# A change to a kernel

A Trainium2 kernel in raw Bass. Each change is traced through the code before it is run; then its result is given, and at the end why.

## The inputs

From the reference program:

~~~python
D_MODEL = 1024
BATCH = 1
SEQ = 256
DEPTH = 2
DEC_BATCH = 8
DEC_SEQ = 4
PAST_LEN = 2048
PAGE_SIZE = 128
W_A = D_MODEL // 2
CONV_A = 3
W_B = D_MODEL // 2
POOL_WINDOWS = (2, 4, 8, 16)
N_POOL_GROUPS = len(POOL_WINDOWS)
POOL_GROUP = W_B // N_POOL_GROUPS
POOL_BUF = max(POOL_WINDOWS) - 1
W_C = D_MODEL
LRU_HEADS = 8
LRU_HEAD_DIM = W_C // LRU_HEADS
CONV_C = 4
LRU_C = 8.0
W_D = D_MODEL // 2
CONV_D = 31
N_BRANCH = 4
IN_A = 3 * W_A
IN_B = W_B
IN_C = 2 * W_C
IN_D = 2 * W_D
IN_G = N_BRANCH * D_MODEL
OFF_B = IN_A
OFF_C = OFF_B + IN_B
OFF_D = OFF_C + IN_C
OFF_G = OFF_D + IN_D
IN_TOTAL = OFF_G + IN_G
PEER_HEADS = 8
N_KEYS = 128
N_EXPERTS = N_KEYS * N_KEYS
KEY_DIM = 128
PEER_TOPK = 16
PEER_BLOCK = 256
EPS = 1e-6
kernel_name = 'hybrid_conv_pool_rglru_conformer_peer_step'
~~~

The reference program's inputs, by name, type and shape:

~~~text
x_prompt: float32 [1, 256, 1024]
x_sample: float32 [8, 4, 1024]
state_conv_a: float32 [2, 8, 2, 512]
state_pool: float32 [2, 8, 15, 512]
state_conv_c: float32 [2, 8, 3, 1024]
state_lru_h: float32 [2, 8, 1024]
state_conv_d: float32 [2, 8, 30, 512]
norm1_g: float32 [2, 1024]
w_in: float32 [2, 1024, 9216]
b_gate: float32 [2, 4096]
conv_a_w: float32 [2, 3, 512]
pool_w: float32 [2, 4, 128, 128]
pool_scale: float32 [2, 512]
conv_c_w: float32 [2, 4, 1024]
conv_c_b: float32 [2, 1024]
lru_wa: float32 [2, 8, 128, 128]
lru_ba: float32 [2, 1024]
lru_wi: float32 [2, 8, 128, 128]
lru_bi: float32 [2, 1024]
lru_lambda: float32 [2, 1024]
conv_d_w: float32 [2, 31, 512]
conv_d_b: float32 [2, 512]
ln_d_g: float32 [2, 512]
ln_d_b: float32 [2, 512]
w_pa: float32 [2, 512, 1024]
w_pb: float32 [2, 512, 1024]
w_pc: float32 [2, 1024, 1024]
w_pd: float32 [2, 512, 1024]
w_out: float32 [2, 1024, 1024]
norm2_g: float32 [2, 1024]
peer_wq: float32 [2, 1024, 2048]
peer_keys: float32 [2, 8, 2, 128, 128]
peer_u: float32 [2, 16384, 1024]
peer_v: float32 [2, 16384, 1024]
final_g: float32 [1024]
~~~

## The kernel

This version passes the check below. Parts that the changes do not touch are left out, as marked.

~~~python
from contextlib import ExitStack
import concourse.bass as bass
from concourse import mybir
F32 = mybir.dt.float32
F32R = mybir.dt.float32r
U32 = mybir.dt.uint32
ALU = mybir.AluOpType
ACT = mybir.ActivationFunctionType
AX = mybir.AxisListType
P = 128
DM = 1024
KC = DM // P
TP, NB, TS = 256, 8, 4
T = TP + NB * TS
DEPTH = 2
EPS = 1e-6
RING = 4
# ... lines 18 to 25 left out
HEADS, TOPK, NKEYS = 8, 16, 128
# ... lines 27 to 39 left out
_n = 0
for _name, _w in PARAMS:
    PCOL[_name] = _n
    _n += _w
NPAR = _n
SECTIONS = [("B", 1, (8, 8, 8, 8)), ("C", 4, (8, 8, 8, 8)), ("S", 1, (4, 8, 4, 4)), ("D", 2, (8, 8, 8, 8)),
# ... lines 46 to 53 stand in the diff
for _name, _groups, _w in SECTIONS:
    FIRST[_name] = _n
    _n += _groups
FIRST["U"], GROUPS["U"] = FIRST["U"] - 1, 32
TOTAL = RING * _n
def group(name, g):
    return g + FIRST[name]
def number(name, g, s):
    return RING * group(name, g) + s
EVAC = {"B": 0, "C": 4, "D": 20, "A": 28, "XB": 40, "XC": 48, "XA": 56, "DG": 64, "OUT": 72, "WQ": 80, "U": 80}
BRANCHES = {"XB": (1, 0), "XC": (2, 1), "XA": (0, 2), "DG": (3, 3)}
UTAIL = 18
UGATED = UTAIL + 1
BATCHES = T // 4
GGROUPS = 3
UREST = UGATED + GGROUPS
BEFORE, DURING = RING * UGATED, RING * GGROUPS
# ... lines 71 to 81 stand in the diff
        self.eng, self.sem, self.n, self.var = eng, sem, 0, 0
    def did(self, ins):
        ins.then_inc(self.sem, 1)
        self.n += 1
    def settle(self):
        self.eng.wait_ge(self.sem, self.n + self.var)
# ... lines 88 to 91 left out
    def loop(self, count, body, per):
        before = self.n
        with self.eng.Fori(0, count) as i:
            self.var = i * per
            body(i)
            assert self.n == before + per, (self.n - before, per)
        self.var = 0
        self.n = before + per * count
def build(nc, w_first, x_in, params_in, final_in, pool_first, ext_in, h0_in, w_in, w_pool, w_lru, w_ab, w_c, w_d, w_out,
          w_q, w_keys, w_u, w_v, x_keep, y_out, ext_out, h_out):
    with ExitStack() as ctx:
# ... lines 103 to 107 left out
        def place(name, offset, shape, dt=F32):
            n = 1
            for d in shape:
                n *= d
            assert offset + n <= words, name
            return nc.alloc_sbuf_tensor_at(name, [P] + list(shape), dt, offset=start + 4 * offset)
        o_x = (NKEYS + DURING) * T
# ... lines 115 to 117 left out
        raw = [place(f"raw{s}", o_w + s * DM, [KC, P]) for s in range(RING)]
        w_high = [place(f"w_high{s}", o_w + 4 * DM + s * 512, [4, P], F32R) for s in range(RING)]
# ... lines 120 to 156 left out
        def over(name, slot, c, dt=F32, skip=0):
            return place(name, offs[slot] + skip * T, [c, T], dt)[:, :, :]
# ... lines 159 to 163 left out
        wins = [place(f"win{i}", offs["d_gate"] + i * 512, [row("b")])[:, :] for i in range(2)]
# ... lines 165 to 173 left out
                "d": (over("yd_high", "d_val", CA, F32R), over("yd_low", "d_gate", CA, F32R)),
                "merged": (over("merged_high", "xconv", KC, F32R), over("merged_low", "yg", KC, F32R)),
                "x": (xh[:, :, :], xl[:, :, :])}
        stat = place("stat", o_stat, [2, T])
        h_last = place("h_last", o_stat + 2 * T, [CC, 1 + NB])
        h0 = place("h0", o_stat + 2 * T + 72, [CC, NB])
# ... lines 180 to 186 stand in the diff
        o_r = UTAIL * RING * T
        s_all = place("s_all", o_r, [TILES, HC * NKEYS])
        eq = place("eq", o_r + 6144, [HK * TOPK])[:, :]
        s_work = eq.rearrange("p (c i) -> p c i", c=HC)
        cand = place("cand", o_r + 8192, [HEADS, 256])
        vals = place("vals", o_r + 10240, [HC, TOPK])
        idxs = place("idxs", o_r + 10496, [HC, TOPK], U32)
        idxf = place("idxf", o_r + 10752, [HC, TOPK])
        best = place("best", o_r + 11008, [HEADS, TOPK])
        pos = place("pos", o_r + 11136, [HEADS, TOPK], U32)
        posab = place("posab", o_r + 11264, [2, HK], U32)
# ... lines 198 to 205 stand in the diff
        setup_loaded, setup_made = sem("setup_loaded"), sem("setup_made")
        landed = [sem(f"landed{s}") for s in range(RING)]
        gates_free, lru_a = sem("gates_free"), sem("lru_a")
        high_done, low_done = sem("high_done"), sem("low_done")
        half_done = sem("half_done")
        evacuated = sem("evacuated")
        x_raw, x_high, x_saved, x_loaded = (sem(n) for n in ("x_raw", "x_high", "x_saved", "x_loaded"))
        q_low_out = sem("q_low_out")
        q_high_out, c_high_out, c_low_out = (sem(n) for n in ("q_high_out", "c_high_out", "c_low_out"))
# ... lines 215 to 221 left out
        chunk_merged, x_ready = sem("chunk_merged"), sem("x_ready")
# ... lines 223 to 230 left out
        first_sem, last_sem = landed[0], route_step
# ... lines 232 to 247 left out
        def norm_square(act, c):
            nc.scalar.activation(sq[:, c, :], x[:, c, :], ACT.Square).then_inc(squared, 1)
        def norm_sum(pe, n, first, end):
            for k in range(first, end):
                pe.wait_ge(squared, KC * n + k + 1)
                last = nc.tensor.matmul(bank[4][:, 0:T], ones[:, :], sq[:, k, :], start=(k == 0), stop=(k == KC - 1))
            return last
# ... lines 255 to 270 left out
        def norm_high(act, n):
            for k in range(KC):
                act.wait_ge(x_raw, KC * n + k + 1)
                nc.scalar.activation(xh[:, k, :], xnf[:, k, :], ACT.Copy).then_inc(x_high, 1)
        def load_next(sp, after, s):
            sp.dma_start(raw[s][:, :, :], w_first[after, s].rearrange("p (k m) -> p k m", k=KC))\
              .then_inc(first_in if s < 2 else rest_in, 16)
# ... lines 278 to 280 left out
        def next_low_parts(pool):
            for s in range(2):
                for half in range(2):
                    slot = 2 * s + half
                    pool.wait_ge(next_high, slot + 1)
                    nc.gpsimd.tensor_tensor(w_low[slot][:, :, :], raw[s][:, 4 * half:4 * half + 4, :],
                                            w_high[slot][:, :, :].bitcast(F32), ALU.subtract).then_inc(next_low, 1)
            pool.wait_ge(next_low, 4)
        with nc.Block() as block:
            @block.sync
            def _(sp):
                sp.dma_start(x[:, :, :], x_in.rearrange("p (k t) -> p k t", k=KC)).then_inc(x_here, 16)
                sp.dma_start(par[:, :], params_in[0]).then_inc(par_in, 16)
                for s in range(RING):
                    load_next(sp, 0, s)
                sp.dma_start(final_g[:, :], final_in).then_inc(setup_loaded, 16)
                sp.dma_start(first_cnt[:, :, :], pool_first).then_inc(setup_loaded, 16)
                sp.wait_ge(setup_loaded, 32)
            @block.scalar
            def _(act):
# ... lines 301 to 305 left out
                act.wait_ge(first_in, 32)
# ... lines 307 to 310 left out
            def _(pe):
                pe.wait_ge(setup_made, 1)
                norm_sum(pe, 0, 0, KC).then_inc(sums, 1)
# ... lines 314 to 337 left out
        with nc.Fori(0, DEPTH) as layer:
            with nc.Block() as block:
                @block.sync
                def _(sp):
                    def load(name, g, s, src):
                        sp.wait_ge(low_done, 2 * number(name, g, s) - 2 * RING + 2)
                        width = WIDTH[name][s]
                        sp.dma_start(raw[s][:, 0:width, :], src.rearrange("p (k m) -> p k m", k=width))\
                          .then_inc(landed[s], 16)
                    sp.wait_ge(first_in, 32 * layer + 32)
                    sp.wait_ge(rest_in, 32 * layer + 32)
                    for s in range(RING):
                        nc.sync.sem_inc(landed[s], 16)
# ... lines 351 to 354 left out
                    sp.dma_start(h0[:, :, :], h0_in[layer]).then_inc(ext_loaded, 16)
# ... lines 356 to 362 left out
                    with sp.Fori(0, 5) as g:
                        for s in range(RING):
                            load("D", g, s, w_in[layer, 4 * g + (20 + s)])
                    for name, w in (("XB", w_ab[layer, 1]), ("XC", w_c[layer]), ("XA", w_ab[layer, 0])):
                        with sp.Fori(0, 4) as g:
                            for s in range(0, RING, 2):
                                load(name, g, s, w_in[layer, 2 * g + (40 + KC * BRANCHES[name][0] + s // 2)])
                                load(name, g, s + 1, w[2 * g + s // 2])
                    with sp.Fori(0, 2) as g:
                        for s in range(RING):
                            load("DG", g, s, w_in[layer, 4 * g + (40 + KC * BRANCHES["DG"][0] + s)])
                    with sp.Fori(0, 2) as g:
                        for s in range(RING):
                            load("DP", g, s, w_d[layer, 4 * g + s])
                    with sp.Fori(0, 2) as g:
                        for s in range(RING):
                            load("OUT", g, s, w_out[layer, 4 * g + s])
                    with sp.Fori(0, 4) as g:
                        for s in range(RING):
                            load("WQ", g, s, w_q[layer, 4 * g + s])
                    for s in range(RING):
                        load("U0", 0, s, w_u[layer, s])
                    for s in range(RING):
                        load("KEYS", 0, s, w_keys[layer, s])
# ... lines 387 to 401 stand in the diff
                        load_next(sp, layer + 1, s)
                @block.gpsimd
                def _(pool):
                    for m in "abcd":
                        last = nc.gpsimd.memset(ext[m][:, :, 0:PAD[m]], 0.0)
                    last.then_inc(padded, 1)
                    def low(grp, s, width=8):
                        for half in range(width // 4):
                            n = 2 if width == 4 else 1
                            pool.wait_ge(high_done, 8 * grp + (2 * s + half + n))
                            slot = 2 * (s % 2) + half
                            nc.gpsimd.tensor_tensor(w_low[slot][:, :, :], raw[s][:, 4 * half:4 * half + 4, :],
                                                    w_high[slot][:, :, :].bitcast(F32), ALU.subtract)\
                              .then_inc(low_done, n)
                    def full_groups(first, count):
                        with pool.Fori(0, count) as g:
                            for s in range(RING):
                                low(g + first, s)
                    def narrow_group(name, g):
                        for s in range(RING):
                            low(group(name, g), s, WIDTH[name][s])
# ... lines 423 to 433 left out
                    full_groups(FIRST["U"] + 1, UGATED - 1)
# ... lines 435 to 443 left out
                    for s in range(2):
                        low(group("U", UGATED), s)
                    odd_onehot(1)
                    for m in range(DURING):
                        grp, s = group("U", UGATED) + (m + 2) // RING, (m + 2) % RING
                        for half in range(2):
                            pool.wait_ge(high_done, 8 * grp + (2 * s + half + 1))
                            slot = 2 * (s % 2) + half
                            nc.gpsimd.tensor_tensor(w_low[slot][:, :, :], raw[s][:, 4 * half:4 * half + 4, :],
                                                    w_high[slot][:, :, :].bitcast(F32), ALU.subtract)\
                              .then_inc(low_done, 1)
                            for b in range(HALF_BATCHES * half, HALF_BATCHES * (half + 1)):
                                k = TILE_BATCHES * m + b + 2
                                if b % 2 and k < BATCHES:
# ... lines 458 to 464 stand in the diff
                    res = [bank[s][:, 0:T] for s in range(8)]
                    def product(out, high, low, moving, start, stop):
                        m_high, m_low = moving
                        nc.tensor.matmul(out, high, m_high, start=start, stop=False)
                        nc.tensor.matmul(out, high, m_low, start=False, stop=False)
                        return nc.tensor.matmul(out, low, m_high, start=False, stop=stop)
                    def halves(name, g, s):
                        width = WIDTH[name][s]
                        for half in range(width // 4):
                            n = 2 if width == 4 else 1
                            pe.wait_ge(low_done, 2 * number(name, g, s) + (half + n))
                            slot = 2 * (s % 2) + half
                            yield 4 * half, w_high[slot], w_low[slot], n
                    def tile(name, g, s, out, src, evac=True, first=None):
# ... lines 479 to 481 left out
                        elif evac and name != "B":
                            pe.wait_ge(evacuated, RING * g + (EVAC[name] + s - RING + 1))
                        width = WIDTH[name][s]
                        high, low = pair[src]
                        for k0, wh, wl, n in halves(name, g, s):
                            for k in range(4):
                                if first is not None:
                                    pe.wait_ge(first[0], first[1] + k0 + k + 1)
                                last = product(out, wh[:, k, :], wl[:, k, :], (high[:, k0 + k, :], low[:, k0 + k, :]),
                                               k0 + k == 0, k0 + k == width - 1)
                            last.then_inc(half_done, n)
                    def first_pair(name, n):
                        high, low = pair["x"]
                        for (k0, wh0, wl0, _), (_, wh1, wl1, _) in zip(halves(name, 0, 0), halves(name, 0, 1)):
                            for k in range(4):
                                pe.wait_ge(normed, KC * n + k0 + k + 1)
                                for s, wh, wl in ((0, wh0, wl0), (1, wh1, wl1)):
                                    last = product(res[s], wh[:, k, :], wl[:, k, :], (high[:, k0 + k, :], low[:, k0 + k, :]),
                                                   k0 + k == 0, k0 + k == KC - 1)
                                    if k == 3 and (s == 0 or k0 > 0):
                                        last.then_inc(half_done, 1 + s)
# ... lines 503 to 509 left out
                    for s, src in enumerate(("p_b", "xconv", "xconv", "xconv")):
                        pe.wait_ge(pooled if s == 0 else c_conv, 1)
                        high, low = pair[src]
                        for k0, wh, wl, count in halves("S", 0, s):
                            k0 += 4 * (s == 3)
                            for k in range(4):
# ... lines 516 to 520 left out
                                last.then_inc(*((extra_done, 1) if k < 3 else (half_done, count)))
# ... lines 522 to 526 left out
                            tile("A", g, s, res[s], "x")
                    def branch(name, src):
                        turn = BRANCHES[name][1]
                        pe.wait_ge(y_ready, turn + 1)
                        with pe.Fori(0, GROUPS[name]) as g:
                            for s in range(0, RING, 2):
                                pe.wait_ge(evacuated, 2 * g + (EVAC[name] + s // 2 - 1))
# ... lines 534 to 540 left out
                    pe.wait_ge(evacuated, EVAC["DG"])
# ... lines 542 to 566 left out
                    norm_sum(pe, 0, 6, KC).then_inc(sums, 1)
                    pe.wait_ge(evacuated, EVAC["WQ"])
# ... lines 569 to 578 left out
                    for s in range(RING):
                        for _, wh, wl, count in halves("KEYS", 0, s):
                            for tt in range(TILES):
# ... lines 582 to 589 left out
                                last.then_inc(*((scores_done, 1) if tt < TILES - 1 else (half_done, count)))
                    def u_group(g):
                        for s in range(RING):
                            tile("U", g, s, res[s], "x")
# ... lines 594 to 602 left out
                    def gates_of(k):
# ... lines 604 to 609 left out
                        for t in range(4):
                            last = nc.tensor.matmul(bank[4 + b][:, t * P:(t + 1) * P], one1[b][:, t, :],
# ... lines 612 to 614 left out
                    for m in range(DURING):
                        g, s = UGATED + m // RING, m % RING
                        pe.wait_ge(evacuated, RING * g + (EVAC["U"] + s - RING + 1))
                        for k0, wh, wl, n in halves("U", g, s):
                            for k in range(4):
                                last = product(res[s], wh[:, k, :], wl[:, k, :], (xh[:, k0 + k, :], xl[:, k0 + k, :]),
                                               k0 + k == 0, k0 + k == KC - 1)
                            last.then_inc(half_done, n)
                            for b in range(HALF_BATCHES):
                                gates_of(TILE_BATCHES * m + HALF_BATCHES * (k0 // 4) + b)
# ... lines 625 to 673 stand in the diff
                    A = nc.scalar.activation
                    def split(grp, s, width=8):
                        act.wait_ge(landed[s], 16 * grp + 16)
                        for half in range(width // 4):
                            act.wait_ge(half_done, 8 * grp + (2 * s + half - 3))
                            A(w_high[2 * (s % 2) + half][:, :, :], raw[s][:, 4 * half:4 * half + 4, :], ACT.Copy)\
                                .then_inc(high_done, 2 if width == 4 else 1)
                    def ahead(name, g, s, following=(8, 8)):
                        if s < 2:
                            split(group(name, g), s + 2, WIDTH[name][s + 2])
                        else:
                            split(group(name, g) + 1, s - 2, following[s - 2])
                    def step(name, g, s, out, func=ACT.Copy, following=(8, 8), signal=evacuated, **kw):
                        ahead(name, g, s, following)
                        act.wait_ge(half_done, 2 * number(name, g, s) + 2)
                        A(out, bank[s][:, 0:T], func, **kw).then_inc(signal, 1)
                    nc.scalar.sem_inc(high_done, 4)
                    norm_high(act, 0)
                    act.wait_ge(ext_loaded, 16 * 5)
                    def into_ext(m, name, g, s, c):
                        ahead(name, g, s)
                        act.wait_ge(half_done, 2 * number(name, g, s) + 2)
                        A(prompt_of(ext[m], m, c), bank[s][:, 0:TP], ACT.Copy)
                        A(samples_of(ext[m], m, c), by_seq(bank[s][:, 0:T]), ACT.Copy).then_inc(evacuated, 1)
                    for s in range(RING):
                        into_ext("b", "B", 0, s, s)
                    for g in range(2):
                        for s in range(RING):
                            into_ext("c", "C", g, s, 4 * g + s)
                        if g == 0:
                            act.wait_ge(softplus_arg, 1)
                            A(lru[:, 1, :], lru[:, 0, :], ACT.Exp, scale=-1.0).then_inc(softplus_exp, 1)
# ... lines 706 to 710 left out
                    for s in range(RING):
                        for half in range(WIDTH["S"][s] // 4):
                            for k in range(4):
                                if k < 3:
                                    act.wait_ge(extra_done, n - n // 4 + 1)
                                else:
                                    act.wait_ge(half_done, 2 * number("S", 0, s) + (half + 1 if WIDTH["S"][s] == 8 else 2))
# ... lines 718 to 735 left out
                    for s in range(RING):
                        step("D", 0, s, d_val[:, s, :])
                        for c in (2 * s, 2 * s + 1):
                            A(aa[:, c, :], rg[:, c, :], ACT.Exp, scale=lru[:, 6, c:c + 1]).then_inc(lru_a, 1)
# ... lines 740 to 745 left out
                    for g in range(3):
                        for s in range(RING):
                            step("A", g, s, ua[:, 4 * g + s, :], following=WIDTH["XB"][:2] if g == 2 else (8, 8))
                            if (g, s) == (0, 3):
                                act.wait_ge(lru_ratio, 1)
                                A(rg, rg, ACT.Sqrt).then_inc(lru_root, 1)
# ... lines 752 to 768 left out
                    for m in "bcda":
                        act.dma_start(ext_out[m][layer], ext[m][:, :, TP:TP + tail(m)]).then_inc(stored, 16)
                    act.dma_start(h_out[layer], h_last[:, :, :]).then_inc(stored, 16)
                    for s in range(RING):
                        gate_of("DG", 0, s, s)
                        if s == LN_TILES[0]:
                            act.wait_ge(ln_centred, 1)
                            A(d_gate, cd, ACT.Square).then_inc(ln_squared, 1)
# ... lines 777 to 790 left out
                    for g in range(2):
                        for s in range(RING):
                            ahead("OUT", g, s)
                            c = 4 * g + s
                            act.wait_ge(evacuated, EVAC["OUT"] + c + 1)
# ... lines 796 to 810 left out
                    with act.Fori(1, UTAIL) as g:
                        for s in range(RING):
                            step("U", g, s, acts[:, 4 * g + s, :], ACT.Gelu_apprx_tanh)
                    act.wait_ge(selected, TILES)
                    A(routed[:, :, 2, :], routed[:, :, 2, :], ACT.Exp).then_inc(weighed, 1)
                    act.wait_ge(x_saved, 16)
                    for s in range(RING):
                        step("U", UTAIL, s, acts[:, 4 * UTAIL + s, :], ACT.Gelu_apprx_tanh)
                    def keep_spread(k):
                        act.wait_ge(spread_out, k + 1)
                        A(acts[:, AFTER:NKEYS + DURING, 4 * k:4 * k + 4],
                          bank[4 + k % 2][:, :].rearrange("p (t i) -> p i t", t=4)[:, BEFORE:P, :], ACT.Copy)\
                            .then_inc(spread_kept, 1)
                    for m in range(DURING):
                        g, s = UGATED + m // RING, m % RING
                        grp, s2 = group("U", UGATED) + (m + 2) // RING, (m + 2) % RING
                        act.wait_ge(landed[s2], 16 * grp + 16)
                        for half in range(2):
                            act.wait_ge(half_done, 2 * number("U", g, s) + half + 1)
                            A(w_high[2 * (s % 2) + half][:, :, :], raw[s2][:, 4 * half:4 * half + 4, :], ACT.Copy)\
                                .then_inc(high_done, 1)
                            if half == 1:
                                A(acts[:, BEFORE + m, :], bank[s][:, 0:T], ACT.Gelu_apprx_tanh).then_inc(evacuated, 1)
                            for b in range(HALF_BATCHES):
                                keep_spread(TILE_BATCHES * m + HALF_BATCHES * half + b)
# ... lines 836 to 893 stand in the diff
                def _(dve):
                    V = nc.vector
                    steps = Steps(dve, v_step)
                    did, settle = steps.did, steps.settle
                    def conv_tap(m, out, bias):
                        e, n = ext[m], CHUNKS[m]
                        col = PCOL["conv_" + m]
                        def tap(j):
                            for c in range(n):
# ... lines 903 to 907 left out
                                if isinstance(j, int):
                                    b = pcol(bias, c) if bias else 0.0
                                    did(V.tensor_scalar(o_p, pr, w, b, ALU.mult, ALU.add))
                                    did(V.tensor_scalar(o_s, sa, w, b, ALU.mult, ALU.add))
                                else:
                                    did(V.scalar_tensor_tensor(o_p, pr, w, o_p, ALU.mult, ALU.add))
                                    did(V.scalar_tensor_tensor(o_s, sa, w, o_s, ALU.mult, ALU.add))
# ... lines 915 to 923 left out
                    def split(src, name, signal=None):
# ... lines 925 to 930 left out
                        else:
                            last.then_inc(signal, 1)
                    V.sem_inc(gates_free, 2)
                    dve.wait_ge(par_in, 16 * layer + 16)
# ... lines 935 to 937 left out
                    dve.wait_ge(evacuated, EVAC["B"] + 4)
# ... lines 939 to 985 left out
                    dve.wait_ge(evacuated, EVAC["C"] + 8)
# ... lines 987 to 998 left out
                    dve.wait_ge(evacuated, EVAC["D"] + 8)
# ... lines 1000 to 1025 left out
                    def merge(name, g, s, after):
                        turn = BRANCHES[name][1]
                        c = 2 * g + s // 2
                        dve.wait_ge(half_done, 2 * number(name, g, s) + 2)
                        dve.wait_ge(evacuated, 2 * g + (EVAC[name] + s // 2 + 1))
                        out = acc[:, c, :] if turn == 0 else prod[:, s, :]
                        V.tensor_tensor(out, bank[4 + s][:, 0:T], gates[:, c, :], ALU.mult).then_inc(gates_free, 1)
# ... lines 1033 to 1044 left out
                    dve.wait_ge(evacuated, EVAC["A"] + 12)
# ... lines 1046 to 1060 left out
                    V.tensor_tensor(cd, cd, stat[:, 0:1, :].to_broadcast([P, CA, T]), ALU.subtract).then_inc(ln_centred, 1)
# ... lines 1062 to 1074 left out
                    def last_merge(g):
                        for s in range(RING):
                            c = 4 * g + s
                            dve.wait_ge(half_done, 2 * number("DP", g, s) + 2)
# ... lines 1079 to 1087 left out
                    dve.wait_ge(evacuated, EVAC["DG"] + KC)
                    steps.loop(2, last_merge, 2 * RING)
                    for g in range(2):
                        for s in range(RING):
                            dve.wait_ge(half_done, 2 * number("OUT", g, s) + 2)
                            c = 4 * g + s
                            V.tensor_tensor(x[:, c, :], x[:, c, :], bank[s][:, 0:T], ALU.add).then_inc(evacuated, 1)
# ... lines 1095 to 1100 left out
                    with dve.Fori(0, 4) as g:
                        for s in range(RING):
                            dve.wait_ge(q_high_out, RING * g + (s + 1))
                            c = 4 * g + s
                            V.tensor_tensor(q_low[:, c, 0:T], bank[s][:, 0:T], q_high[:, c, 0:T].bitcast(F32),
                                            ALU.subtract).then_inc(q_low_out, 1)
                    n = 0
                    for s in range(RING):
                        for tt in range(TILES):
                            if tt < TILES - 1:
                                dve.wait_ge(scores_done, 2 * s + tt + 1)
                            else:
                                dve.wait_ge(half_done, 2 * number("KEYS", 0, s) + 2)
# ... lines 1114 to 1135 left out
                    def route(tt):
# ... lines 1137 to 1143 left out
                        first = v4[:, :, 0, :].unsqueeze(3).to_broadcast([P, HEADS, TOPK, TOPK])
# ... lines 1145 to 1202 left out
                    def weigh(k):
                        a = acts[:, 0:BEFORE, 4 * k:4 * k + 4]
                        V.tensor_tensor(a, a, bank[4 + k % 2][:, :].rearrange("p (t i) -> p i t", t=4)[:, 0:BEFORE, :],
                                        ALU.mult).then_inc(spread_out, 1)
                    dve.wait_ge(evacuated, EVAC["U"] + BEFORE)
# ... lines 1208 to 1211 left out
                        weigh(k)
                        if k + 2 < BATCHES:
                            onehots_of(k + 2)
                    dve.wait_ge(spread_kept, BATCHES)
                    for n in range(GGROUPS):
                        dve.wait_ge(evacuated, EVAC["U"] + BEFORE + RING * (n + 1))
# ... lines 1218 to 1262 stand in the diff
            nc.all_engine_barrier()
        with nc.Block() as block:
            @block.sync
            def _(sp):
                sp.wait_ge(rest_in, 32 * (DEPTH + 1))
                sp.wait_ge(par_in, 16 * (DEPTH + 1))
# ... lines 1269 to 1276 left out
def kernel(**inputs):
    import numpy as np
    import concourse.bacc as bacc
    from concourse.bass_utils import run_bass_kernel_spmd
    a = {k: np.asarray(v) for k, v in inputs.items()}
    f32 = np.float32
# ... lines 1283 to 1299 left out
    def ext_rows(s, m):
        v = s.reshape(DEPTH, NB, PAD[m], CHUNKS[m], P).transpose(0, 4, 3, 1, 2)
        out = np.zeros((DEPTH, P, CHUNKS[m], NB, PAD[m] + TS), f32)
        out[..., :PAD[m]] = v
        return out.reshape(DEPTH, P, CHUNKS[m], NB * (PAD[m] + TS))
    v = a["peer_v"].reshape(DEPTH, NKEYS, NKEYS, KC, P).transpose(0, 2, 3, 1, 4)
    def v_tiles(blocks):
        return blocks.reshape(DEPTH, -1, KC, P, P).transpose(0, 1, 3, 2, 4).reshape(DEPTH, -1, P, DM)
    xt = np.concatenate([a["x_prompt"].reshape(TP, DM), a["x_sample"].reshape(NB * TS, DM)])
    arrays = {
        "x_in": xt.reshape(T, KC, P).transpose(2, 1, 0).reshape(P, KC * T),
        "params_in": np.concatenate([params, np.zeros((1,) + params.shape[1:], f32)]),
        "final_in": a["final_g"].reshape(KC, P).T,
        "pool_first": np.broadcast_to(np.array([[1.0 / min(t + 1, 2 << g) for t in range(16)] for g in range(CA)], f32),
# ... lines 1314 to 1317 left out
        "w_in_t": w_in,
        "w_first": np.concatenate([w_in[:, :RING], np.zeros((1, RING, P, DM), f32)]),
        "w_pool": a["pool_w"].transpose(0, 2, 1, 3).reshape(DEPTH, P, CA * P),
        "w_lru": np.stack([a["lru_wa"].transpose(0, 2, 1, 3), a["lru_wi"].transpose(0, 2, 1, 3)], 1)
                   .reshape(DEPTH, 2, P, CC * P),
        "w_ab": np.stack([tiles(a["w_pa"]), tiles(a["w_pb"])], axis=1),
# ... lines 1324 to 1331 stand in the diff
    def dram(name, shape, kind):
        return nc.dram_tensor(name, shape, F32, kind=kind).ap()
    i = {k: dram(k, v.shape, "ExternalInput") for k, v in arrays.items()}
    y = dram("y_out", (P, KC * T), "ExternalOutput")
    ext_out = {m: dram(f"ext_out_{m}", (DEPTH, P, CHUNKS[m], tail(m)), "ExternalOutput") for m in "abcd"}
    h_out = dram("h_out", (DEPTH, P, CC, 1 + NB), "ExternalOutput")
    build(nc, i["w_first"], i["x_in"], i["params_in"], i["final_in"], i["pool_first"], {m: i[f"ext_{m}"] for m in "abcd"}, i["h0_in"],
          i["w_in_t"], i["w_pool"], i["w_lru"], i["w_ab"], i["w_c"], i["w_d"], i["w_out_t"], i["w_q"], i["w_keys"],
          i["w_u"], i["w_v"], nc.dram_tensor("x_keep", (P, KC * T), F32).ap(), y, ext_out, h_out)
# ... lines 1341 to 1350 left out
    return tuple(np.ascontiguousarray(o) for o in outs)
~~~

## The check

Each version is built for the chip and then run in the instruction-level simulator with its race detector on. The run must end, and the outputs must be finite and agree with the reference within bounds. A version can fail by a data race, a semaphore race, a deadlock, NaN or inf, wrong values, a read of memory that it has not written, or a refusal by the build. The simulator fills memory that was never written with NaN and refuses most reads of bytes that still belong to an earlier tile.

## Change 1, to the kernel above

~~~diff
--- before.py
+++ after.py
@@ -46,8 +46,7 @@
             ("A", 3, (8, 8, 8, 8)), ("XB", 4, (8, 4, 8, 4)), ("XC", 4, (8, 8, 8, 8)), ("XA", 4, (8, 4, 8, 4)),
             ("DG", 2, (8, 8, 8, 8)), ("DP", 2, (4, 4, 4, 4)),
             ("OUT", 2, (8, 8, 8, 8)), ("WQ", 4, (8, 8, 8, 8)), ("U0", 1, (8, 8, 8, 8)), ("KEYS", 1, (4, 4, 4, 4)),
-            ("U", 31, (8, 8, 8, 8)), ("VA", 9, (8, 8, 8, 8)),
-            ("VB", 20, (8, 8, 8, 8)), ("VC", 3, (8, 8, 8, 8))]
+            ("U", 31, (8, 8, 8, 8)), ("V", 32, (8, 8, 8, 8))]
 GROUPS = {name: groups for name, groups, _ in SECTIONS}
 WIDTH = {name: widths for name, _, widths in SECTIONS}
 FIRST, _n = {}, 0
@@ -71,11 +70,8 @@
 AFTER = BEFORE + DURING
 TILE_BATCHES = BATCHES // DURING
 HALF_BATCHES = TILE_BATCHES // 2
-VA_KEYS, VA_CHUNKS, VA_PERIOD = 48, 6, 12
-PERIODS = VA_KEYS * VA_CHUNKS // KC // VA_PERIOD
-PERIOD_KEYS = VA_KEYS // PERIODS
+X_KEYS = 48
 LN_TILES = (2, 1)
-VC_SQUARES = range(3, 3 + VA_CHUNKS)
 QCOLS = TILES * P
 class Steps:
     def __init__(self, eng, sem):
@@ -180,7 +176,7 @@
         h0a = place("h0a", o_stat + 2 * T + 136, [CC, NB])
         lru = place("lru", o_stat + 2 * T + 200, [8, CC])
         x = place("x", o_res, [KC, T])
-        x_back = place("x_back", VA_KEYS * T, [KC, T])
+        x_back = place("x_back", X_KEYS * T, [KC, T])
         q_high = place("q_hi", RING * T, [HC, QCOLS], F32R)
         q_low = place("q_lo", RING * T + HC * QCOLS, [HC, QCOLS], F32R)
         acts = place("acts", 0, [NKEYS + DURING, T])
@@ -198,8 +194,9 @@
         posf = place("posf", o_r + 11520, [2, HK])
         left = place("left", o_r + 11776, [4, 256])
         assert o_r + 12800 <= o_res
-        c_high = place("c_hi", o_x + KC * T, [RING, T], F32R)
-        c_low = place("c_lo", o_x + KC * T + RING * T, [RING, T], F32R)
+        c_high = place("c_hi", NKEYS * T, [RING, T], F32R)
+        c_low = place("c_lo", (NKEYS + RING) * T, [RING, T], F32R)
+        c_bank = [(c + RING) % KC for c in range(KC)]
         bank = [ctx.enter_context(nc.psum_tensor(f"bank{i}", [P, 512], F32)) for i in range(8)]
         first_in, rest_in, par_in = sem("first_in"), sem("rest_in"), sem("par_in")
         x_here = sem("x_here")
@@ -387,15 +384,16 @@
                     with sp.Fori(1, GROUPS["U"]) as g:
                         for s in range(RING):
                             load("U", g, s, w_u[layer, 4 * g + s])
-                    with sp.Fori(0, 12) as g:
-                        for s in range(RING):
-                            load("VA", g, s, w_v[layer, 4 * g + s])
+                    x_group = X_KEYS // RING + 2
+                    with sp.Fori(0, x_group + 1) as g:
+                        for s in range(RING):
+                            load("V", g, s, w_v[layer, 4 * g + s])
                     sp.wait_ge(x_saved, 16)
-                    sp.wait_ge(half_done, 2 * number("VB", 2, 0))
+                    sp.wait_ge(half_done, 2 * number("V", x_group, 0))
                     sp.dma_start(x_back[:, :, :], x_keep.rearrange("p (k t) -> p k t", k=KC)).then_inc(x_loaded, 16)
-                    with sp.Fori(12, 32) as g:
-                        for s in range(RING):
-                            load("VA", g, s, w_v[layer, 4 * g + s])
+                    with sp.Fori(x_group + 1, GROUPS["V"]) as g:
+                        for s in range(RING):
+                            load("V", g, s, w_v[layer, 4 * g + s])
                     sp.dma_start(par[:, :], params_in[layer + 1]).then_inc(par_in, 16)
                     for s in range(RING):
                         sp.wait_ge(low_done, 2 * (TOTAL - RING + s) + 2)
@@ -458,7 +456,7 @@
                                     odd_onehot(k)
                     for s in (2, 3):
                         low(group("U", UREST), s)
-                    full_groups(group("U", UREST + 1), GROUPS["U"] - UREST - 1 + GROUPS["VA"] + GROUPS["VB"] + GROUPS["VC"])
+                    full_groups(group("U", UREST + 1), GROUPS["U"] - UREST - 1 + GROUPS["V"])
                     next_low_parts(pool)
                 @block.tensor
                 def _(pe):
@@ -625,49 +623,30 @@
                     with pe.Fori(UREST, GROUPS["U"]) as g:
                         u_group(g)
                     def block_product(c, slot, wh, wl, start=False, stop=False):
-                        return product(res[c], wh, wl, (c_high[:, slot, :], c_low[:, slot, :]), start, stop)
-                    def va_period(n, first=False):
-                        for j in range(VA_PERIOD):
-                            for c0, wh, wl, signal in halves("VA", 3 * n + j // RING, j % RING):
-                                for c in range(4):
-                                    i, chunk = divmod(KC * j + c0 + c, VA_CHUNKS)
-                                    if chunk == 0:
-                                        pe.wait_ge(c_low_out, PERIOD_KEYS * n + (i + 1))
-                                    last = block_product(chunk, i % RING, wh[:, c, :], wl[:, c, :], start=(first and i == 0))
+                        return product(bank[c_bank[c]][:, 0:T], wh, wl, (c_high[:, slot, :], c_low[:, slot, :]), start, stop)
+                    def v_group(g, first=False):
+                        for s in range(RING):
+                            pe.wait_ge(c_low_out, RING * g + (s + 1))
+                            for c0, wh, wl, signal in halves("V", g, s):
+                                if first and s == 0 and c0 > 0:
+                                    pe.wait_ge(evacuated, EVAC["U"] + NKEYS)
+                                for c in range(c0, c0 + 4):
+                                    last = block_product(c, s, wh[:, c - c0, :], wl[:, c - c0, :], start=(first and s == 0))
                                 last.then_inc(half_done, signal)
-                    def vb_group(g, first=False, end=False):
-                        for s in range(RING):
-                            pe.wait_ge(c_low_out, RING * g + (VA_KEYS + s + 1))
-                            for c0, wh, wl, signal in halves("VB", g, s):
-                                for c in range(c0, c0 + 4):
-                                    last = block_product(c, s, wh[:, c - c0, :], wl[:, c - c0, :],
-                                                         start=(first and s == 0 and c >= VA_CHUNKS),
-                                                         stop=(end and s == RING - 1 and c < VA_CHUNKS))
-                                last.then_inc(half_done, signal)
-                    def vc_group(g, end=False):
-                        for s in range(RING):
-                            for c0, wh, wl, signal in halves("VC", g, s):
-                                for c in range(4):
-                                    slot, odd = divmod(c0 + c, 2)
-                                    if odd == 0:
-                                        pe.wait_ge(c_low_out, 4 * RING * g + (NKEYS + 4 * s + slot + 1))
-                                    last = block_product(VA_CHUNKS + odd, slot, wh[:, c, :], wl[:, c, :],
-                                                         stop=(end and s == RING - 1 and slot == 3))
-                                last.then_inc(half_done, signal)
-                            if end and s == RING - 2:
-                                pe.wait_ge(x_ready, VA_CHUNKS)
-                                norm_sum(pe, 1, 0, 6)
-                    pe.wait_ge(evacuated, EVAC["U"] + NKEYS)
-                    va_period(0, first=True)
-                    with pe.Fori(1, PERIODS) as n:
-                        va_period(n)
-                    vb_group(0, first=True)
-                    with pe.Fori(1, GROUPS["VB"] - 1) as g:
-                        vb_group(g)
-                    vb_group(GROUPS["VB"] - 1, end=True)
-                    with pe.Fori(0, GROUPS["VC"] - 1) as g:
-                        vc_group(g)
-                    vc_group(GROUPS["VC"] - 1, end=True)
+                    v_group(0, first=True)
+                    with pe.Fori(1, GROUPS["V"] - 1) as g:
+                        v_group(g)
+                    pe.wait_ge(c_low_out, NKEYS)
+                    for s in range(RING):
+                        if s == RING - 1:
+                            norm_sum(pe, 1, 0, 4)
+                        for c0, wh, wl, signal in halves("V", GROUPS["V"] - 1, s):
+                            c = 2 * s + c0 // RING
+                            for slot in range(RING):
+                                last = block_product(c, slot, wh[:, slot, :], wl[:, slot, :], stop=(slot == RING - 1))
+                            last.then_inc(half_done, signal)
+                            if c == KC - 2:
+                                norm_sum(pe, 1, 4, 6)
                     norm_sum(pe, 1, 6, KC).then_inc(sums, 1)
                 @block.scalar
                 def _(act):
@@ -836,58 +815,39 @@
                     act.wait_ge(spread, BATCHES)
                     for s in range(RING):
                         step("U", UREST, s, ungated[s], ACT.Gelu_apprx_tanh)
-                    with act.Fori(UREST + 1, GROUPS["U"]) as g:
+                    def c_split(i, slot):
+                        A(c_high[:, slot, :], acts[:, i, :], ACT.Copy).then_inc(c_high_out, 1)
+                    def u_ungated(g):
                         for s in range(RING):
                             act.wait_ge(tile_gated, RING * g + (s + 1 - RING * (UREST + 1)))
                             step("U", g, s, ungated[s], ACT.Gelu_apprx_tanh)
+                    with act.Fori(UREST + 1, GROUPS["U"] - 1) as g:
+                        u_ungated(g)
                     act.wait_ge(during_gated, GGROUPS)
-                    def c_split(i, slot):
-                        A(c_high[:, slot, :], acts[:, i, :], ACT.Copy).then_inc(c_high_out, 1)
-                    def v_half_ahead(g, s, half):
-                        grp = group("VA", g)
-                        s2 = (s + 2) % RING
-                        if half == 0:
-                            act.wait_ge(landed[s2], 16 * grp + (16 if s < 2 else 32))
-                        act.wait_ge(half_done, 2 * number("VA", g, s) + (half + 1))
-                        A(w_high[2 * (s % 2) + half][:, :, :], raw[s2][:, 4 * half:4 * half + 4, :], ACT.Copy)\
-                            .then_inc(high_done, 1)
                     for i in range(RING):
                         c_split(i, i)
-                    with act.Fori(0, PERIODS) as n:
-                        for j in range(VA_PERIOD):
-                            group_in = 3 * n + j // RING
-                            for half, h in enumerate((2 * j + KC // 2, 2 * j + KC // 2 + 1)):
-                                v_half_ahead(group_in, j % RING, half)
-                                if h % 3 != 1:
-                                    i = 2 * (h // 3) + (1 if h % 3 == 0 else 2)
-                                    c_split(PERIOD_KEYS * n + i, i % RING)
+                    u_ungated(GROUPS["U"] - 1)
                     act.wait_ge(tile_gated, NKEYS - AFTER)
-                    with act.Fori(0, GROUPS["VB"] - 1) as g:
-                        for s in range(RING):
-                            ahead("VB", g, s)
-                            c_split(RING * g + (VA_KEYS + s + RING), s)
-                    for s in range(RING):
-                        ahead("VB", GROUPS["VB"] - 1, s)
-                        c_split(s, s)
-                    for t in range(RING * GROUPS["VC"]):
-                        g, s = divmod(t, RING)
-                        for half in range(2):
-                            act.wait_ge(half_done, 2 * number("VC", g, s) + half + 1)
-                            if t < RING * GROUPS["VC"] - 1:
-                                for i in (2 * half, 2 * half + 1):
-                                    c_split(4 * t + 4 + i, i)
-                            if t < RING * GROUPS["VC"] - 2:
-                                v_half_ahead(g + GROUPS["VA"] + GROUPS["VB"], s, half)
-                            else:
-                                act.wait_ge(first_in, 32 * layer + 64)
+                    last_v = GROUPS["V"] - 1
+                    with act.Fori(0, last_v) as g:
+                        for s in range(RING):
+                            ahead("V", g, s)
+                            c_split(RING * g + (s + RING), s)
+                    for s in range(RING):
+                        if s < 2:
+                            ahead("V", last_v, s)
+                        else:
+                            act.wait_ge(first_in, 32 * layer + 64)
+                            for half in range(2):
+                                act.wait_ge(half_done, 2 * number("V", last_v, s) + half + 1)
                                 next_high_part(s - 2, half)
-                        if t in VC_SQUARES:
-                            act.wait_ge(x_ready, t - VC_SQUARES[0] + 1)
-                            norm_square(act, t - VC_SQUARES[0])
-                        if t == RING * GROUPS["VC"] - 1:
-                            for c in range(VA_CHUNKS, KC):
+                        if s > 0:
+                            for c in (2 * s - 2, 2 * s - 1):
                                 act.wait_ge(x_ready, c + 1)
                                 norm_square(act, c)
+                    for c in (KC - 2, KC - 1):
+                        act.wait_ge(x_ready, c + 1)
+                        norm_square(act, c)
                     act.wait_ge(sums, 2)
                     root(act, DM)
                 @block.vector
@@ -1218,45 +1178,27 @@
                         a = acts[:, BEFORE + RING * n:BEFORE + RING * (n + 1), :]
                         V.tensor_tensor(a, a, acts[:, NKEYS + RING * n:NKEYS + RING * (n + 1), :], ALU.mult)\
                          .then_inc(during_gated, 1)
-                    with dve.Fori(UREST, GROUPS["U"]) as g:
+                    def low_activations(n, slot):
+                        dve.wait_ge(c_high_out, n + 1)
+                        V.tensor_tensor(c_low[:, slot, :], acts[:, n, :], c_high[:, slot, :].bitcast(F32), ALU.subtract)\
+                         .then_inc(c_low_out, 1)
+                    def gate_tiles(g):
                         for s in range(RING):
                             dve.wait_ge(evacuated, RING * g + (EVAC["U"] + s + 1))
                             V.tensor_tensor(acts[:, 4 * g + s, :], acts[:, 4 * g + s, :], ungated[s], ALU.mult)\
                              .then_inc(tile_gated, 1)
-                    def low_activations(n, i, slot):
-                        dve.wait_ge(c_high_out, n + 1)
-                        V.tensor_tensor(c_low[:, slot, :], acts[:, i, :], c_high[:, slot, :].bitcast(F32), ALU.subtract)\
-                         .then_inc(c_low_out, 1)
-                    def before(j):
-                        return (KC * (j + 2) - 1) // VA_CHUNKS + 1
-                    for i in range(before(-1)):
-                        low_activations(i, i, i)
-                    def va_lows(n):
-                        for j in range(VA_PERIOD):
-                            for i in range(before(j - 1), before(j)):
-                                low_activations(PERIOD_KEYS * n + i, PERIOD_KEYS * n + i, i % RING)
-                    with dve.Fori(0, PERIODS) as n:
-                        va_lows(n)
-                    n = VA_KEYS + before(-1)
-                    while n < VA_KEYS + RING:
-                        low_activations(n, n, n % RING)
-                        n += 1
-                    with dve.Fori(1, GROUPS["VB"]) as g:
-                        for s in range(RING):
-                            low_activations(RING * g + (VA_KEYS + s), RING * g + (VA_KEYS + s), s)
-                    def result(c):
-                        V.tensor_tensor(x[:, c, :], x_back[:, c, :], bank[c][:, 0:T], ALU.add).then_inc(x_ready, 1)
-                    for t in range(RING * GROUPS["VC"]):
-                        for slot in range(RING):
-                            low_activations(4 * t + NKEYS + slot, 4 * t + slot, slot)
-                        if t + 1 in VC_SQUARES:
-                            if t + 1 == VC_SQUARES[0]:
-                                dve.wait_ge(half_done, 2 * number("VB", GROUPS["VB"] - 1, 3) + 2)
-                                dve.wait_ge(x_loaded, 16)
-                            result(t + 1 - VC_SQUARES[0])
-                    dve.wait_ge(half_done, 2 * TOTAL)
-                    for c in range(VA_CHUNKS, KC):
-                        result(c)
+                    with dve.Fori(UREST, GROUPS["U"] - 1) as g:
+                        gate_tiles(g)
+                    for i in range(RING):
+                        low_activations(i, i)
+                    gate_tiles(GROUPS["U"] - 1)
+                    with dve.Fori(1, GROUPS["V"]) as g:
+                        for s in range(RING):
+                            low_activations(RING * g + s, s)
+                    dve.wait_ge(x_loaded, 16)
+                    for c in range(KC):
+                        dve.wait_ge(half_done, 2 * number("V", GROUPS["V"] - 1, c // 2) + c % 2 + 1)
+                        V.tensor_tensor(x[:, c, :], x_back[:, c, :], bank[c_bank[c]][:, 0:T], ALU.add).then_inc(x_ready, 1)
                     dve.wait_ge(x_ready, KC)
                     inverse_root(dve, steps, 3)
             nc.sync.sem_clear(range(first_sem.num, last_sem.num + 1))
@@ -1324,8 +1266,7 @@
         "w_c": tiles(a["w_pc"]), "w_d": tiles(a["w_pd"]), "w_out_t": tiles(a["w_out"]), "w_q": tiles(a["peer_wq"]),
         "w_keys": a["peer_keys"].reshape(DEPTH, 4, 4, NKEYS, P).transpose(0, 1, 4, 2, 3).reshape(DEPTH, 4, P, 4 * P),
         "w_u": a["peer_u"].reshape(DEPTH, NKEYS, NKEYS, KC, P).transpose(0, 2, 4, 3, 1).reshape(DEPTH, NKEYS, P, DM),
-        "w_v": np.concatenate([v_tiles(v[:, :VA_KEYS, :VA_CHUNKS]), v_tiles(v[:, VA_KEYS:]),
-                               v_tiles(v[:, :VA_KEYS, VA_CHUNKS:])], axis=1),
+        "w_v": np.concatenate([v_tiles(v[:, :NKEYS - RING]), v_tiles(v[:, NKEYS - RING:].transpose(0, 2, 1, 3, 4))], axis=1),
     }
     arrays = {k: np.ascontiguousarray(v) for k, v in arrays.items()}
     nc = bacc.Bacc("TRN2", target_bir_lowering=False, num_devices=1, dynamic_dma_scratch_size=1024)
~~~

### Trace

1. The diff, hunk by hunk.
   - SECTIONS: `VA`, `VB`, `VC` (9+20+3 groups) become `V` with 32 groups of width 8, so TOTAL is unchanged.
   - Constants: `X_KEYS = 48` replaces `VA_KEYS` and its relatives; `VC_SQUARES` goes.
   - `x_back`: still rows 48 to 55 of acts.
   - `c_high`/`c_low`: move from `o_x + KC * T` to acts rows 128–131 and 132–135. `c_bank` maps chunk c to bank (c+4)%8.
   - SP: loads of V; the `x_back` load is gated by `half_done` at V group 14.
   - Pool: one count in `full_groups`.
   - PE: `v_group` plus a chunk-major last group, with `norm_sum(pe, 1, ...)` pieces inside it.
   - ACT: c_splits start before U's last group; new last-group loop with `next_high_part` and `norm_square`.
   - DVE: lows 0 to 3 before U's last gating; one result loop.
   - Host: `w_v` re-laid.

2. Numbers of V. FIRST["V"] + 32 = _n, so number("V", 31, 3) = TOTAL − 1. The tail loads, which wait on `2 * (TOTAL - RING + s) + 2`, name exactly the last group. Pool's count is 32 − UREST − 1 + 32, as many groups as 9+20+3 gave. Sequence closed by the equal totals.

3. Does the new c_high overwrite live acts rows? Rows 128–139 are read by DVE in the three multiplies that increment `during_gated`. ACT issues its first c_split after `act.wait_ge(during_gated, GGROUPS)`, an engine-attached completion count of 3. The same wait follows all `weigh` calls in DVE order, and their completions were chained through `spread_out` and `spread_kept`, so rows 0 to 3 are final. The scratch at o_r ends at word 20736 + 12800 = 33536, below 128·288 = 36864. The addresses of `x`, `sq` and `ungated` are on lines left out, so overlap with those cannot be settled.

4. Slot reuse. For g=0, s=0: `ahead("V", 0, 0)` splits slot 2, whose second half waits `half_done` ≥ 8·grp + 2·2 + 1 − 3 = 8·grp + 2. That is item s=0 finished, so c_split(4, 0) may overwrite slot 0. A middle trip, g=15, s=3, splits V group 16 slot 1 and waits 8·(grp+1) + 0, item 3 of group 15 done. The last trip g=30 fills keys 124 to 127. c_low is written only after `c_high_out` n+1, behind the same release. Slots are safe.

5. Do banks 4–7 free up before `v_group(0)` writes chunks 0–3? PE waits `c_low_out` ≥ 1, which DVE issues after `dve.wait_ge(spread_kept, BATCHES)`; each `keep_spread` had waited on the `weigh` of the same bank. Banks 0–3 receive chunks 4–7 only after `pe.wait_ge(evacuated, EVAC["U"] + NKEYS)`, all U tiles read. Both bank sets close.

6. Startup order around U group 31. DVE gates up to group 30, does lows 0–3, then gates 31. ACT does c_splits 0–3 after `during_gated`, then `u_ungated(31)`, whose `tile_gated` thresholds concern groups up to 30. PE's first V half needs c_low_out and weights split by ACT inside step U 31. Nothing there waits on a later item.

7. x_back. SP issues groups 0 to 14, then waits 2·number("V", 14, 0): keys 0 to 55 consumed by PE. Rows 48 to 55 are therefore past their c_split and low reads. SP's loads for group 14 need only older `low_done` values. This load is ordered.

8. Weight layout of the last group. The last four keys become [KC, 4 keys], so tile s holds chunk 2s in blocks 0–3 and chunk 2s+1 in blocks 4–7. PE uses `c = 2 * s + c0 // RING` and `wh[:, slot, :]`. These agree.

9. `norm_sum` in bank 4, which held chunk 0. Its start=True clears bank 4's bits, as the Trainium skill's PSUM page says of `first_mm`. It waits on squared of chunk 0, which follows `x_ready` 1, which follows DVE's read of bank 4 through `c_bank[0]`. No collision with the result read.

10. Is the interleaving of PE and ACT in the last group satisfiable? Let N = 2·TOTAL. Item s=0 ends at half_done N−6, s=1 at N−4, s=2 at N−2, and s=3 has halves N−1 (c=6) and N (c=7). Before item 3, PE runs `norm_sum(pe, 1, 0, 4)`, needing squared ≥ 8+4 = 12. ACT squares chunks 0,1 at s=1. At s=2 it first waits N−3 and N−2, both reached, and then squares 2,3. DVE's results 0–3 need half_done N−7 to N−4. So this first piece passes.

11. The second piece. After chunk 6, `if c == KC - 2: norm_sum(pe, 1, 4, 6)` runs on PE with half_done at N−1. It waits squared ≥ 8+4+1 = 13, the square of chunk 4. Only ACT's `norm_square` increments squared, and for chunks 4,5 it stands under `if s > 0` at s=3, after the `for half in range(2)` loop. That loop's second trip waits `2 * number("V", last_v, s) + half + 1` = 2·(TOTAL−1) + 2 = N.

12. Can N be reached without PE passing the norm_sum? half_done is incremented by `last.then_inc(half_done, signal)` with signal 1 for width 8. The increment to N hangs on chunk 7's products, which PE issues after the norm_sum in its queue. PE's waits block in program order. Chunk 7 waits for squared 13; squared 13 waits for N; N waits for chunk 7. DVE cannot break it: its results 4 and 5 need only N−3 and N−2 and merely raise x_ready.

13. Could surplus counts open the circle? The `half_done` arithmetic is exact elsewhere: `first_pair` gives 1+1+2 = 4 and width-4 items give 2. squared's base of 8 matches `KC * n` with n=1. Any clearing of squared before layer 0 is on lines left out; a leftover of 8 there could not open the circle in the next layer, after the `sem_clear` across the semaphore range.

14. Removed waits. The old code ran its partial norm_sum after item s=2 of its last group, when ACT had squared six chunks by t=8, well before t=11's half waits. The new order puts chunks 4 and 5 behind the last half.

15. Weighing: the circle of steps 11 and 12 arises on every schedule. An overlap of c_high or c_low with unseen buffers is only possible and has no printed support. The forecast is that the run stops with PE waiting on squared and ACT on half_done in V's last group.

Verdict before the run: it deadlocks (chance of passing: 4 in 100).

### Result

The version deadlocked.

~~~text
DeadlockException: Deadlock detected!
simulate(): machine quiescent with 49 timeline(s) still parked — deadlock:
  core 0 I-1992: parked on SemWait { wait: SyncWait { sync_type: semaphore, id: 164, ant_name: Some("next_high"), wait_mode: sem_ge_imm, wait_value: Some(4), wait_reg: None }, receive_overhead_ns: 35 }
  core 0 I-5701: parked on SemWait { wait: SyncWait { sync_type: semaphore, id: 126, ant_name: Some("squared"), wait_mode: sem_ge_imm, wait_value: Some(13), wait_reg: None }, receive_overhead_ns: 29 }
~~~

## Trying a fix

Steps 11 and 12 found this circle. The message's `squared` 13 is the wait of `norm_sum(pe, 1, 4, 6)` before chunk 7; `next_high` 4 fits Pool's last wait, unmet while ACT awaits that half. PE must issue chunk 7 before summing squares 4 and 5.

~~~diff
--- before.py
+++ after.py
@@ -646,7 +646,5 @@
                                 last = block_product(c, slot, wh[:, slot, :], wl[:, slot, :], stop=(slot == RING - 1))
                             last.then_inc(half_done, signal)
-                            if c == KC - 2:
-                                norm_sum(pe, 1, 4, 6)
-                    norm_sum(pe, 1, 6, KC).then_inc(sums, 1)
+                    norm_sum(pe, 1, 4, KC).then_inc(sums, 1)
                 @block.scalar
                 def _(act):
~~~

Chunk 7's increment no longer stands behind `squared` 13, so ACT passes its last half, squares chunks 4 to 7, and the single sum over 4 to `KC` gets counts 13 to 16. `start` and `stop` still fall on k 0 and 7, and chunk 7 uses bank 3, not bank 4. The remaining risk is an overlap of the moved `c_high` or `c_low` with a left-out buffer, which the deadlock may have hidden. A pass is likelier. Chance of passing: 88 in 100.

The patched version passed the check.

The run confirms that the circle is gone. The patched version was not run on a chip. The patch cures the fault, giving up the sum over chunks 4 and 5 between chunks 6 and 7. PE need not change: ACT could square both between the waits of its last tile's halves, since `x_ready` 5 and 6 need only N−3 and N−2. Pool's last wait is `pool.wait_ge(next_low, 4)`; `next_high` 4 is the one before it.

## Why change 1 failed

Each engine meets its waits in program order, so work that raises a count cannot stand behind a wait that needs this count. Before the change PE summed six squares ahead of its last VC tile, and ACT squared all six before it waited for that tile. The Trainium skill's page "Debugging Trainium Hangs" lists unsatisfiable semaphore waits as a cause of hangs, so a chip should hang too (not run).

The trace in hindsight. The forecast before the first run was right, and steps 11 and 12, which hold, decided it.

Step 3 left overlaps with `x`, `sq` and `ungated` to left-out lines. Step 5 closes banks 4 and 5 by `4 + k % 2`; the last earlier use of banks 6 and 7 is not fully printed. Step 13 guessed at a leftover count; the deadlock shows that no leftover opened the circle in both layers, and the printed lines do not say in which layer the run stopped. The patched version's pass makes the open overlaps of step 3 harmless to the check only.

To carry over. When a wait for another engine is moved ahead of some work on one engine, list what the other engine must wait for before it raises that count: if any of those waits needs the work now behind the moved wait, the two queues block each other.
